# A change to a kernel

A Trainium2 kernel in raw Bass. Each change is traced through the code before it is run; then its result is given, and at the end why.

## The inputs

From the reference program:

~~~python
D_MODEL = 1024
BATCH = 1
SEQ = 128
DEPTH = 1
DEC_BATCH = 1
DEC_SEQ = 256
PAST_LEN = 128
GRID_W = 64
FOURIER_WIDTH = D_MODEL
N_FOURIER_GROUPS = 8
FOURIER_GROUP_DIM = FOURIER_WIDTH // N_FOURIER_GROUPS
N_RET_HEADS = D_MODEL // 256
RET_HEAD_DIM = 128
RET_WIDTH = N_RET_HEADS * RET_HEAD_DIM
CHUNK = 128
IN_WIDTH = FOURIER_WIDTH + 4 * RET_WIDTH + 2 * D_MODEL
N_EXPERTS = 64
N_EXPERT_GROUPS = 8
TOPK_GROUPS = 4
TOP_K = 8
EXPERT_DIM = 256
SHARED_DIM = 256
ROUTED_SCALE = 2.5
ROPE_BASE = 10000.0
EPS = 1e-6
kernel_name = 'hybrid_fnet_retention_moe_diffusion_step'
_drawn_inputs = setup_inputs
def setup_inputs(seed: int = 0) -> dict:
    key = jax.random.key(seed)
    ks = jax.random.split(key, 32)
    f32 = jnp.float32
    n = lambda i, shape, s: jax.random.normal(ks[i], shape, f32) * s
    gam = 1.0 - 2.0 ** (-5.0 - jnp.arange(N_RET_HEADS, dtype=f32))
    decay0 = jnp.log(gam) - jnp.log1p(-gam)
    st_shape = (DEC_BATCH, DEPTH, N_RET_HEADS, RET_HEAD_DIM, RET_HEAD_DIM)
    return {
        'x_prompt': n(0, (BATCH, SEQ, D_MODEL), 1.0),
        'x_sample': n(1, (DEC_BATCH, DEC_SEQ, D_MODEL), 1.0),
        'state_ret_fwd': n(2, st_shape, 0.5),
        'state_ret_bwd': n(3, st_shape, 0.5),
        'c': n(4, (DEC_BATCH, D_MODEL), 1.0),
        'c_ctx': n(5, (D_MODEL,), 1.0),
        'w_ada': n(6, (DEPTH, D_MODEL, 6 * D_MODEL), 0.5 * D_MODEL ** -0.5),
        'b_ada': n(7, (DEPTH, 6 * D_MODEL), 0.02),
        'norm1_g': 1.0 + n(8, (DEPTH, D_MODEL), 0.01),
        'norm2_g': 1.0 + n(9, (DEPTH, D_MODEL), 0.01),
        'w_in': n(10, (DEPTH, D_MODEL, IN_WIDTH), D_MODEL ** -0.5),
        'ret_decay_fwd': decay0[None] + n(11, (DEPTH, N_RET_HEADS), 0.01),
        'ret_decay_bwd': decay0[None] + n(12, (DEPTH, N_RET_HEADS), 0.01),
        'ret_gn_g': 1.0 + n(13, (DEPTH, RET_WIDTH), 0.01),
        'w_four_out': n(14, (DEPTH, FOURIER_WIDTH, D_MODEL), FOURIER_WIDTH ** -0.5),
        'w_ret_out': n(15, (DEPTH, RET_WIDTH, D_MODEL), RET_WIDTH ** -0.5),
        'w_out': n(16, (DEPTH, D_MODEL, D_MODEL), D_MODEL ** -0.5),
        'w_router': n(17, (DEPTH, D_MODEL, N_EXPERTS), D_MODEL ** -0.5),
        'router_bias': n(18, (DEPTH, N_EXPERTS), 0.01),
        'w_exp_gate': n(19, (DEPTH, N_EXPERTS, D_MODEL, EXPERT_DIM), D_MODEL ** -0.5),
        'w_exp_up': n(20, (DEPTH, N_EXPERTS, D_MODEL, EXPERT_DIM), D_MODEL ** -0.5),
        'w_exp_down': n(21, (DEPTH, N_EXPERTS, EXPERT_DIM, D_MODEL), EXPERT_DIM ** -0.5),
        'w_shared_gate': n(22, (DEPTH, D_MODEL, SHARED_DIM), D_MODEL ** -0.5),
        'w_shared_up': n(23, (DEPTH, D_MODEL, SHARED_DIM), D_MODEL ** -0.5),
        'w_shared_down': n(24, (DEPTH, SHARED_DIM, D_MODEL), SHARED_DIM ** -0.5),
        'final_norm_g': 1.0 + n(25, (D_MODEL,), 0.01),
    }
def setup_inputs(seed=0):
    import zlib
    import numpy as np
    out = dict(_drawn_inputs(seed))
    spreads = {}
    factors = {'state_ret_fwd': 5.785,
     'state_ret_bwd': 4.86,
     'norm1_g': 5.297,
     'norm2_g': 3.075,
     'ret_gn_g': 6.639,
     'final_norm_g': 5.604}
    for name, (base, spread) in spreads.items():
        noise = np.random.default_rng([zlib.crc32(name.encode()), seed]).standard_normal(out[name].shape)
        drawn = base * np.exp(spread * noise) if base else spread * noise
        out[name] = __import__('jax').numpy.asarray(drawn.astype(out[name].dtype))
    for name, factor in factors.items():
        out[name] = (out[name] * factor).astype(out[name].dtype)
    return out
~~~

## The kernel

This version passes the check below. Parts that the changes do not touch are left out, as marked.

~~~python
import numpy as np
import concourse.bass as bass
from concourse import mybir
from concourse.alu_op_type import AluOpType as ALU
from contextlib import ExitStack
F32 = mybir.dt.float32
BF16 = mybir.dt.bfloat16
I32 = mybir.dt.int32
ACT = mybir.ActivationFunctionType
AX = mybir.AxisListType
P = 128
D = 1024
KC = D // P
CTX, LAT = 128, 256
T = CTX + LAT
TT = T // P
HC, HL = CTX // 2 + 1, LAT // 2 + 1
# ... lines 18 to 43 left out
NOVER = (T - SLOTS) // FSLOTS
# ... lines 45 to 47 left out
def constants():
    a = np.arange
    parts = {}
    parts["ident"] = np.eye(P)
# ... lines 52 to 54 left out
    n = (CTX * P) ** -0.5
# ... lines 56 to 72 left out
    parts["token"] = np.tile(a(T)[None] - T, (P, 1))
# ... lines 74 to 76 left out
    cols = [p + 1, p + 1 + P, LAT - p, LAT - P - p, CTX - 1 - p, p,
# ... lines 78 to 81 left out
    for k in ["ident", "cols"] + [k for k in parts if k not in ("ident", "cols")]:
# ... lines 83 to 93 left out
PLACES = (("ada2", 0), ("ada3", 1), ("win0", 2), ("ada0", 3), ("ada1", 4), ("win1", 5), ("win2", 0), ("win3", 1), ("win4", 2),
          ("win5", 3), ("win6", 4), ("four0", 5), ("ada4", 0), ("ada5", 1), ("win7", 2), ("four1", 3), ("ada8", 4), ("ada9", 5),
          ("win8", 0), ("ret", 1), ("ada6", 2), ("ada7", 3), ("win9", 4), ("ada10", 5), ("out0", 0), ("ada11", 3), ("out1", 2))
PIECES = [name for name, _ in PLACES]
PLACE = dict(PLACES)
HELD = {name: [n for n in PIECES[:i] if PLACE[n] == PLACE[name]] for i, name in enumerate(PIECES)}
# ... lines 100 to 108 stand in the diff
            out.extend([(f"ce{j - 1}", "V"), (f"co{j - 1}", "A")])
    for n, eng in (("q", "V"), ("k", "V"), ("v", "A"), ("sw", "A")):
        out.append((f"{n}0", eng))
        if n == "q":
            out.extend([("ce3", "V"), ("co3", "A")])
        out.extend((f"{n}{t}", eng) for t in range(1, TT))
    for t in range(TT):
        out.extend([(f"qT{t}", "A"), (f"kT{t}", "V")])
    out.extend([("state0", "A"), ("state1", "A"), ("sc_ctx", "V")])
    out.extend((f"sc_lat{h}", "V") for h in range(H))
    out.append(("o0", "V"))
    for t in (1, 2):
        out.extend([(f"o{t}", "V"), (f"cross_f{t}", "V"), (f"cross_b{t}", "V")])
    for m in range(KC):
        out.extend([(f"gf{m}", "A"), (f"fo{m}", "V")])
        if m == 5:
            out.extend((f"retT{t}", "V") for t in range(TT))
        if m == 4:
            out.append(("g1s", "V"))
    for m in range(KC):
        out.append((f"gr{m}", "A"))
        if m == 5:
            out.append(("sh2s", "V"))
        out.append((f"ro{m}", "V"))
        if m == 1:
            out.append(("sc2s", "V"))
    def turned(t):
        return [(f"h2T{t}0", "A"), (f"h2T{t}1", "V")]
    def back(t):
        return [(f"back{t}0", "A"), (f"back{t}1", "V")]
    out.extend([("mix00", "V"), ("mix01", "V"), ("mix10", "V"), ("g2s", "V"), ("mix11", "V")])
    out.extend(turned(0) + [("mix20", "V")] + turned(1) + back(0) + [("logitsT0", "A"), ("mix21", "V")])
    out.extend(back(1) + [("logitsT1", "A"), ("sg0", "G"), ("logits0", "A"), ("logits1", "A")] + turned(2))
    out.extend([("su0", "S"), ("logitsT2", "A"), ("sg1", "G"), ("logits2", "A"), ("su1", "S")] + back(2) + [("sg2", "G")])
    out.extend([("rank", "V"), ("count", "V"), ("su2", "S"), ("shT0", "A"), ("rankT", "A"), ("shT1", "A"), ("shT2", "A"),
                ("slots0", "V"), ("slots1", "V"), ("sd00", "V"), ("sd01", "V"), ("start", "V"), ("sd10", "V"), ("sd11", "V"),
                ("items", "V"), ("shift", "V"), ("tokens0a", "A"), ("tokens0b", "A"), ("rank_f", "V"), ("expert_f", "V"), ("sd20", "V"), ("sd21", "V")])
# ... lines 146 to 151 left out
LAST_READ = {f"ada{i}": f"{name}{i % 2}" for name, i0 in (("sh1", 0), ("sc1", 2)) for i in (i0, i0 + 1)}
LAST_READ |= {f"ada{i}": f"{name}s" for name, i0 in (("g1", 4), ("sh2", 6), ("sc2", 8), ("g2", 10)) for i in (i0, i0 + 1)}
LAST_READ |= {"win0": "ush", "win1": "u12", "win2": "q2", "win3": "k2", "win4": "v2", "win5": "sw2", "win6": "gf3",
              "four0": "fo3", "win7": "gf7", "four1": "fo7", "win8": "gr3", "win9": "gr7", "ret": "ro7",
              "out0": "mix20", "out1": "mix21"}
def trunk_kernel(nc, A, outs, consts, dists):
    y_prompt, y_sample, new_f, new_b = outs
    ctx = ExitStack()
    with ctx:
# ... lines 161 to 165 left out
        hT = sb("hT", [P, KC, T])
        U = sb("U", [P, 3072])
        Fm = sb("Fm", [P, 3072])
        VG = sb("VG", [P, 3072])
        QK = sb("QK", [P, 3072])
# ... lines 171 to 177 left out
        condr = sb("condr", [P, KC, 32])
# ... lines 179 to 188 left out
        h2_rows = nc.dram_tensor("h2_rows", [T, ROW], F32, kind="Internal").ap()
        sems = {}
        def sem(name):
            if name not in sems:
                sems[name] = ctx.enter_context(nc.semaphore(name))
            return sems[name]
# ... lines 195 to 197 left out
        ident = const("ident")
# ... lines 199 to 205 left out
        v_nat = VG[:, 0:1536].rearrange("p (t n) -> p t n", t=TT)
        g_nat = VG[:, 1536:3072].rearrange("p (t n) -> p t n", t=TT)
# ... lines 208 to 211 left out
        halves_of = VG[:, 0:8 * HALF].rearrange("p (b g n) -> p b g n", b=2, g=2)
        lg = small[:, 0:8]
        pw = small[:, 8:32].rearrange("p (c h) -> p c h", c=6)
        ssq = small[:, 32:35]
# ... lines 216 to 218 left out
        s8 = small[:, 56:136].rearrange("p (n c) -> p n c", c=8)
# ... lines 220 to 223 left out
        shift_col = small[:, 200:216].rearrange("p (k c) -> p k c", c=2)
        gain_in = small[:, 216:224]
        scale_in = small[:, 224:232]
        shift_in = small[:, 232:240]
        vectors = AB1[0:3 * KC, 0:P]
        x_hat = U[:, :].rearrange("p (t d) -> p t d", t=TT)
        hT_scaled = Fm[:, :].rearrange("p (k t) -> p k t", k=KC)
# ... lines 231 to 245 left out
        tmpg = S0f[:, 0:2 * T].rearrange("p (b t) -> p b t", b=2)
        state_sb = MB[:, :].rearrange("p (d h e) -> p d h e", d=2, h=H)
        shT_sb = MB[:, 0:768].rearrange("p (t j q) -> p t j q", t=TT, j=2)
        row_1 = {"sc1": QK[:, 0:1024], "sh1": QK[:, 1024:2048]}
        junk = {1: VG[:, 2048:3072], 2: VG[:, 2048:3072], 3: QK[:, 0:1024]}
# ... lines 251 to 262 left out
        g1_rows = rows_of(VG, 0)
        g2_rows = rows_of(U, 0)
        HN = [VG[:, 0:1024], VG[:, 1024:2048], VG[:, 2048:3072]]
# ... lines 266 to 268 left out
        hTf = hT[:, :, :].rearrange("p k t -> p (k t)")
        y_sum = hTf.rearrange("p (t n d) -> p t n d", t=TT, n=2)
        xg = [VG[:, 1920:1920 + ROW], QK[:, 0:ROW]]
        xT = QK[:, 2048:3072].rearrange("p (k s) -> p k s", k=KC)
        sg = VG[:, 0:256]
        hid = VG[:, 256:512]
        hidT = VG[:, 512:768].rearrange("p (j s) -> p j s", j=2)
        picked = VG[:, 768:768 + T]
        slotT = VG[:, 1152:1152 + KEEP * T // 2].bitcast(BF16).rearrange("p (n t) -> p n t", n=KEEP)
        slotT_next = U[:, 2624:2624 + T].bitcast(BF16).rearrange("p (h t) -> p h t", h=2)
        slotT_half = MB[:, 0:2 * T].bitcast(BF16).rearrange("p (n t) -> p n t", n=DUOS + 1)
        expert_of = S0f[:, E:E * (DUOS + 1)].rearrange("p (n e) -> p n e", n=DUOS)
        expert_next = VG[:, 1920 + ROW:1920 + ROW + E]
# ... lines 282 to 293 left out
        rankT = U[0:E, 2048:2048 + T]
        rankT_bf = U[0:E, 2048 + T:2048 + T + T // 2].bitcast(BF16)
        rank_f = MB[:, 768:768 + T // 2].bitcast(BF16)
        expert_f = S0f[:, 0:E]
        logitsT = AB1[:, 1024:1024 + T]
# ... lines 299 to 325 left out
        def piece_landed(eng, name):
            eng.wait_ge(sem(f"piece_slot{PLACE[name]}"), 16 * (len(HELD[name]) + 1))
# ... lines 328 to 331 left out
        def emptied(eng, name):
            eng.wait_ge(sem(f"emptied_{TILES[TILE_AT[name]][1]}"), TURN[name])
# ... lines 334 to 355 left out
            src = w_ed[row:row + P, :] if isinstance(row, int) else w_ed[bass.ds(row, P), :]
            sp.dma_start(w[:, 2 * CELL:3 * CELL], src).then_inc(sem(landed), 16)
        def pieces_done(sp, lo, hi):
            for place in range(lo // PIECE, (hi - 1) // PIECE + 1):
                computed(sp, LAST_READ[[name for name, at in PLACES if at == place][-1]])
        @block.sync
# ... lines 362 to 368 stand in the diff
                if name == "win1":
                    sp.dma_start(C[:, NFIRST:NCONST], consts[:, NFIRST:NCONST]).then_inc(sem("consts_in"), 16)
                dst = piece(name).rearrange("p (k n) -> p k n", k=KC)
                if HELD[name]:
                    computed(sp, LAST_READ[HELD[name][-1]])
                landed = sem(f"piece_slot{PLACE[name]}")
# ... lines 375 to 445 left out
        def gather(pool, n, k, landed):
            stand_alone(pool, "pool_passed")
            pool.indirect_dma_start(xg[n], None, h2_rows, bass.IndirectOffsetOnAxis(idx[:, k:k + 1], 0),
                                    bounds_check=T - 1, oob_is_err=False).then_inc(sem(landed), 16)
        @block.gpsimd
        def _(pool):
# ... lines 452 to 459 left out
            computed(pool, "ushT")
# ... lines 461 to 469 left out
            def store_row(name):
                emptied(pool, f"{name}s")
# ... lines 472 to 480 left out
            emptied(pool, "state1")
# ... lines 482 to 484 left out
            emptied(pool, "sc_lat3")
# ... lines 486 to 498 left out
            for t in range(TT):
                emptied(pool, f"back{t}0")
                emptied(pool, f"back{t}1")
# ... lines 502 to 526 left out
        def _(pe):
            mm = nc.tensor.matmul
            turn = [0]
            def bank(name):
                n = TILE_AT[name]
                assert n == turn[0], (name, TILES[turn[0]])
                turn[0] += 1
                if n >= BANKS:
                    before, eng = TILES[n - BANKS]
                    pe.wait_ge(sem(f"emptied_{eng}"), TURN[before])
                return ps[n % BANKS]
            def done(ins):
                ins.then_inc(sem("tile_done"), 1)
            def row_sums(name, i, parts=(0, 1)):
                for j in parts:
                    w = piece(f"ada{i + j}").rearrange("p (k n) -> p k n", k=KC)
                    o = bank(f"{name}{j}")
                    piece_landed(pe, f"ada{i + j}")
                    for k in range(KC):
                        q = k % 4 * 32
                        ins = mm(o[q:q + 32, :], condr[:, k, :], w[:, k, :], start=(k < 4), stop=(k >= KC - 4))
                    done(ins)
            def row_turned(name, j):
                emptied(pe, f"{name}{j}")
                o = bank(f"{name}t{j}")
                for k in range(4):
                    ins = nc.tensor.transpose(o[:, k * P:(k + 1) * P], row_1[name][:, (4 * j + k) * P:(4 * j + k + 1) * P], ident)
                done(ins)
            def turned_1(k):
                o = bank(f"h1T{k}")
                for t in range(TT):
                    ins = nc.tensor.transpose(o[:, t * P:(t + 1) * P], x_hat[:, t, k * P:(k + 1) * P], ident)
                done(ins)
# ... lines 560 to 573 stand in the diff
                o = bank(tile)
                for k in range(KC):
                    ins = mm(o[:, :], h[:, k, t * P:(t + 1) * P], w[:, k, :], start=(k == 0), stop=(k == KC - 1))
                done(ins)
            def features(tile, w, m, rhs, kc):
                o = bank(tile)
                for k in range(kc):
                    ins = mm(o[:, 0:T], w[:, k, m * P:(m + 1) * P], rhs[:, k, :], start=(k == 0), stop=(k == kc - 1))
                done(ins)
            win0, win1 = piece("win0"), piece("win1")
            piece_landed(pe, "win0")
            o = bank("u00")
            for k in range(KC):
# ... lines 587 to 613 stand in the diff
                o = bank(f"pos{g}")
                lat, ctx_part = const("dft_lat"), const("dft_ctx")
                for c in range(2):
                    mm(o[:, 0:2 * HL], u_nat[:, 1 + c, g * P:(g + 1) * P], lat[:, c * 2 * HL:(c + 1) * 2 * HL], start=(c == 0), stop=(c == 1))
                done(mm(o[:, 2 * HL:2 * HALF], u_nat[:, 0, g * P:(g + 1) * P], ctx_part, start=True, stop=True))
            def channels(j):
                emptied(pe, f"pos{2 * j}")
                emptied(pe, f"pos{2 * j + 1}")
                if j < 2:
                    pe.wait_ge(sem("pos_shifted"), 2 * (j + 1))
                for n, name in enumerate(("ce", "co")):
                    o = bank(f"{name}{j}")
                    done(mm(o[:, 0:2 * HALF].rearrange("p (g n) -> p g n", g=2), const("dft_chan")[:, n * P:(n + 1) * P],
                            halves_of[:, j % 2, :, n * HALF:(n + 1) * HALF], start=True, stop=True))
            pe.wait_ge(sem("consts_in"), 16)
            emptied(pe, "u12")
# ... lines 630 to 634 left out
            for i, name in enumerate(("q", "k", "v", "sw")):
                piece_landed(pe, f"win{2 + i}")
                for t in range(TT):
                    projected(f"{name}{t}", piece(f"win{2 + i}"), hT, t)
                    if name == "q" and t == 0:
                        channels(3)
            for t in range(TT):
                for name, nat in (("q", q_nat), ("k", k_nat)):
                    if t:
                        pe.wait_ge(sem(f"{name}_rotated"), t)
                    else:
                        emptied(pe, f"{name}0")
                    o = bank(f"{name}T{t}")
                    for h in range(H):
                        ins = nc.tensor.transpose(o[:, h * P:(h + 1) * P], nat[:, t, h * P:(h + 1) * P], ident)
                    done(ins)
            emptied(pe, "v2")
            for d in range(2):
                pe.wait_ge(sem("kw_ready"), d + 1)
                o = bank(f"state{d}")
                for h in range(H):
                    ins = mm(o[:, h * P:(h + 1) * P], kw[:, d, h * P:(h + 1) * P], v_nat[:, 0, h * P:(h + 1) * P], start=True, stop=True)
                done(ins)
            emptied(pe, "qT2")
            emptied(pe, "kT2")
            o = bank("sc_ctx")
            for h in range(H):
                ins = mm(o[:, h * P:(h + 1) * P], kT[:, h, 0:P], qT[:, h, 0:P], start=True, stop=True)
            done(ins)
            for h in range(H):
                o = bank(f"sc_lat{h}")
                for j in range(2):
                    ins = mm(o[:, j * LAT:(j + 1) * LAT], kT[:, h, (1 + j) * P:(2 + j) * P], qT[:, h, CTX:T], start=True, stop=True)
                done(ins)
            emptied(pe, "sc_ctx")
            o = bank("o0")
            for h in range(H):
                ins = mm(o[:, h * P:(h + 1) * P], sc_sb[:, 4, h * P:(h + 1) * P], v_nat[:, 0, h * P:(h + 1) * P], start=True, stop=True)
            done(ins)
            pe.wait_ge(sem("state_in"), 32)
            for t in (1, 2):
                o = bank(f"o{t}")
                for h in range(H):
                    emptied(pe, f"sc_lat{h}")
                    for j in range(2):
                        ins = mm(o[:, h * P:(h + 1) * P], sc_sb[:, h, j * LAT + (t - 1) * P:j * LAT + t * P],
                                 v_nat[:, 1 + j, h * P:(h + 1) * P], start=(j == 0), stop=(j == 1))
                done(ins)
                for d, name in ((0, "cross_f"), (1, "cross_b")):
                    o = bank(f"{name}{t}")
                    for h in range(H):
                        ins = mm(o[:, h * P:(h + 1) * P], qT[:, h, t * P:(t + 1) * P], S0[:, d, h, :], start=True, stop=True)
                    done(ins)
            def row_of(name):
# ... lines 689 to 693 left out
                for q in range(4):
                    ins = mm(o[q * 32:(q + 1) * 32, :], cols[:, 11:12].broadcast_to([P, 32]), parts[q], start=True, stop=(bias is None))
                if bias is not None:
                    for q in range(4):
                        ins = mm(o[q * 32:(q + 1) * 32, :], cols[0:1, 11:12].broadcast_to([1, 32]), bias[:, q % 2 * 512:(q % 2 + 1) * 512],
                                 start=False, stop=True)
                done(ins)
            emptied(pe, "ce3")
            for m in range(KC):
                i = m // 4
                if m % 4 == 0:
                    piece_landed(pe, f"win{6 + i}")
                    piece_landed(pe, f"four{i}")
                features(f"gf{m}", piece(f"win{6 + i}").rearrange("p (k n) -> p k n", k=KC), m % 4, hT, KC)
                features(f"fo{m}", piece(f"four{i}").rearrange("p (k n) -> p k n", k=KC), m % 4, fmixT, G)
                if m == 5:
                    for t in range(TT):
                        pe.wait_ge(sem("ret_ready"), t + 1)
                        o = bank(f"retT{t}")
                        for h in range(H):
                            ins = nc.tensor.transpose(o[:, h * P:(h + 1) * P], g_nat[:, t, h * P:(h + 1) * P], ident)
                        done(ins)
                if m == 4:
                    row_of("g1")
            for m in range(KC):
                i = m // 4
                if m % 4 == 0:
                    piece_landed(pe, f"win{8 + i}")
                features(f"gr{m}", piece(f"win{8 + i}").rearrange("p (k n) -> p k n", k=KC), m % 4, hT, KC)
                if m == 0:
                    piece_landed(pe, "ret")
                    emptied(pe, "retT2")
# ... lines 726 to 731 left out
            def mixed(t, parts):
                for n in parts:
                    w = piece(f"out{n}").rearrange("p (k n) -> p k n", k=KC)
                    piece_landed(pe, f"out{n}")
                    o = bank(f"mix{t}{n}")
                    for k in range(KC):
                        if t == 0 and n == 0 and k == KC - 1:
                            pe.wait_ge(sem("merged"), KC)
                        ins = mm(o[:, :], mergedT[:, k, t * P:(t + 1) * P], w[:, k, :], start=(k == 0), stop=(k == KC - 1))
                    done(ins)
            def turned_2(t):
                pe.wait_ge(sem("normed2_low"), t + 1)
                for half in range(2):
# ... lines 745 to 747 left out
                    for k in range(4):
                        ins = nc.tensor.transpose(o[:, k * P:(k + 1) * P], x_turn[t][:, half * 4 + k, :], ident)
                    done(ins)
            def turned_back(t):
                emptied(pe, f"h2T{t}0")
                emptied(pe, f"h2T{t}1")
                for half in range(2):
                    o = bank(f"back{t}{half}")
                    for k in range(4):
                        ins = nc.tensor.transpose(o[:, k * P:(k + 1) * P], hT[:, half * 4 + k, t * P:(t + 1) * P], ident)
                    done(ins)
            def logits_T(t):
                emptied(pe, f"h2T{t}0")
                emptied(pe, f"h2T{t}1")
                pe.wait_ge(sem("router_in"), 32)
                o = bank(f"logitsT{t}")
                for k in range(KC):
                    q = k % 2 * E
                    ins = mm(o[q:q + E, 0:P], wr[:, k, :], hT[:, k, t * P:(t + 1) * P], start=(k < 2), stop=(k >= KC - 2))
                done(ins)
            def logits(t):
                emptied(pe, f"logitsT{t}")
                o = bank(f"logits{t}")
                done(mm(o[:, 0:E], logitsT[:, t * P:(t + 1) * P], const("ident_pair"), start=True, stop=True))
            def shared_hidden(tile, w, t):
                pe.wait_ge(sem("shared_in"), 64)
                o = bank(f"{tile}{t}")
                for k in range(KC):
                    ins = mm(o[:, 0:ED], hT[:, k, t * P:(t + 1) * P], w[:, k, :], start=(k == 0), stop=(k == KC - 1))
                done(ins)
            def shared_down(t, n):
                emptied(pe, f"shT{t}")
                o = bank(f"sd{t}{n}")
                for j in range(2):
                    ins = mm(o[:, :], shT_sb[:, t, j, :], sd_w[j][:, n * 512:(n + 1) * 512], start=(j == 0), stop=(j == 1))
                done(ins)
            def shared_T(t):
                emptied(pe, f"su{t}")
                o = bank(f"shT{t}")
                for j in range(2):
                    ins = nc.tensor.transpose(o[:, j * P:(j + 1) * P], s_hid[t][:, j:ED:2], ident)
                done(ins)
# ... lines 790 to 812 left out
            def spread_rows(o, table, at, n, rows):
                m = P // n
                for i in range(n):
                    k = table.shape[0]
                    ins = mm(o[i * m:(i + 1) * m, 0:rows.shape[1]], table[:, at + i:at + i + 1].broadcast_to([k, m]), rows, start=True, stop=True)
                return ins
            def slots_ring(p):
                done(spread_rows(bank(f"slots{p}"), ident_bf, 2 * p, 2, rankT_bf))
# ... lines 821 to 823 left out
            for t in range(TT):
                for u in range(t + 1):
                    ins = mm(o[:, t * E:(t + 1) * E], cbf[:, 0 if u == t else 1, :], sel_bf[:, u, :], start=(u == 0), stop=(u == t))
            done(ins)
            o = bank("count")
            for t in range(TT):
                ins = mm(o[0:E, 0:1], sel_bf[:, t, :], cbf[:, 1, 0:1], start=(t == 0), stop=(t == TT - 1))
            done(ins)
# ... lines 832 to 835 left out
            for t in range(TT):
                ins = nc.tensor.transpose(o[0:E, t * P:(t + 1) * P], r_rank[:, t, :], ident)
            done(ins)
# ... lines 839 to 847 left out
            done(mm(o[0:E, 0:1], cbf[0:E, 0, 0:E], further_bf[0:E, :], start=True, stop=True))
# ... lines 849 to 852 left out
            mm(o[0:1, 0:P], cols[0:E, 8:9], mine, start=True, stop=True)
            mm(o[0:1, P:2 * P], cols[0:E, 11:12], mine, start=True, stop=True)
            done(mm(o[0:1, 2 * P:2 * P + 1], cols[0:E, 11:12], further_n, start=True, stop=True))
            done(mm(bank("shift")[:, 0:1], ahead, cols[0:E, 11:12], start=True, stop=True))
            def tokens(n, lo, hi):
                for k in range(4):
                    ins = nc.tensor.transpose(lo[:, k * P:(k + 1) * P], xg[n][:, k * P:(k + 1) * P], ident)
                first = ins
                for k in range(4, KC):
                    ins = nc.tensor.transpose(hi[:, (k - 4) * P:(k - 3) * P], xg[n][:, k * P:(k + 1) * P], ident)
# ... lines 863 to 866 left out
            for ins in tokens(0, lo, hi):
                done(ins)
            done(mm(bank("rank_f")[:, 0:T], mine, rankT, start=True, stop=True))
            done(mm(bank("expert_f")[:, 0:E], mine, ident[0:E, 0:E], start=True, stop=True))
            shared_down(2, 0)
            shared_down(2, 1)
            def last_in(b):
                emptied(pe, TILES[max(n for n in range(len(TILES)) if n % BANKS == b)][0])
            emptied(pe, "tokens0b")
# ... lines 876 to 894 left out
            def gate_up(p):
# ... lines 896 to 902 left out
                for k in range(KC):
                    for n in range(2):
                        ins = mm(ps[0][n * SLOTS:(n + 1) * SLOTS, :], xT[:, k, n * SLOTS:(n + 1) * SLOTS], expert(2 * s + n)[0][:, k, :, :],
                                 start=(k == 0), stop=(k == KC - 1))
                ins.then_inc(sem("gate_up_done"), 1)
            def hidden_T(p):
# ... lines 909 to 914 left out
                for j in range(2):
                    ins = nc.tensor.transpose(ps[1][:, j * P:(j + 1) * P], hid[:, j:ED:2], ident)
                ins.then_inc(sem("hidT_done"), 1)
            def down(p):
# ... lines 919 to 926 left out
                for h in range(2):
                    for j in range(2):
                        for n in range(2):
                            ins = mm(ps[2 + h][n * SLOTS:(n + 1) * SLOTS, :], hidT[:, j, n * SLOTS:(n + 1) * SLOTS],
                                     expert(2 * s + n)[1][:, j, h * 512:(h + 1) * 512], start=(j == 0), stop=(j == 1))
                    ins.then_inc(sem("down_done"), 1)
            def scatter_tile(k, g, banks):
                t, h = g // 2, g % 2
                for n, y in enumerate((y_hi, y_mid, y_lo)):
                    ins = mm(ps[banks[g]][:, :], slotT[:, k, t * P:(t + 1) * P], y[:, h * 512:(h + 1) * 512], start=(n == 0), stop=(n == 2))
# ... lines 937 to 943 left out
            def slots_of_duo(p):
# ... lines 945 to 951 left out
                spread_rows(ps[7], ident, 2 * j, 2, expert_f).then_inc(sem("slots_done"), 1)
# ... lines 953 to 958 left out
            def gate_up_duo(s):
                for k in range(KC):
                    for c in range(4):
                        ins = mm(ps[0][c * FSLOTS:(c + 1) * FSLOTS, 0:ED], xT[:, k, c * FSLOTS:(c + 1) * FSLOTS],
                                 expert(2 * s + c // 2)[0][:, k, c % 2, :], start=(k == 0), stop=(k == KC - 1))
                ins.then_inc(sem("gate_up_done"), 1)
            def down_duo(s):
                for j in range(2):
                    for c in range(4):
                        ins = mm(ps[2][c * FSLOTS:(c + 1) * FSLOTS, :], hidT[:, j, c // 2 * SLOTS:c // 2 * SLOTS + FSLOTS],
                                 expert(2 * s + c // 2)[1][:, j, c % 2 * 512:(c % 2 + 1) * 512], start=(j == 0), stop=(j == 1))
                ins.then_inc(sem("down_done"), 2)
            def scatter_duo_tile(halves, g):
                t, h = g // 2, g % 2
                for n, y in enumerate((y_hi, y_mid, y_lo)):
                    ins = mm(ps[4 + g % 4][:, :], halves[h][:, t * P:(t + 1) * P], y[:, 0:512], start=(n == 0), stop=(n == 2))
# ... lines 975 to 1052 left out
        def _(act):
            chain = [0]
            turns = [0]
            def link(ins):
                chain[0] += 1
                ins.then_inc(sem("act_chain"), 1)
                act.wait_ge(sem("act_chain"), chain[0])
            def tile(name):
                act.wait_ge(sem("tile_done"), TILE_AT[name] + 1)
                return ps[TILE_AT[name] % BANKS]
            def emptied_by(ins, name):
                assert TURN[name] == turns[0] + 1, name
                turns[0] += 1
                ins.then_inc(sem("emptied_A"), 1)
# ... lines 1067 to 1077 stand in the diff
            nc.scalar.mul(x_hat[:, 2, :], x[:, 2, :], rstd[:, 2:3]).then_inc(sem("x_normed_A"), 1)
            act.wait_ge(sem("vectors_ready"), 1)
            for k in range(1, KC, 2):
                o = tile(f"h1T{k}")
                nc.scalar.mul(hT_scaled[:, k, :], o[:, 0:T], gain_in[:, k:k + 1]).then_inc(sem("emptied_M"), 1)
            for k in range(1, KC, 2):
                act.wait_ge(sem("scale_ready"), k // 4 + 1)
                act.wait_ge(sem("emptied_M"), k // 2 + 1)
                nc.scalar.mul(hT_scaled[:, k, 0:CTX], hT_scaled[:, k, 0:CTX], scale_col[:, k, 0:1])
                nc.scalar.mul(hT_scaled[:, k, CTX:T], hT_scaled[:, k, CTX:T], scale_col[:, k, 1:2]).then_inc(sem("scaled_A"), 1)
            def projected(i, t):
                o = tile(f"u{i}{t}")
# ... lines 1090 to 1100 stand in the diff
            def positions(g):
                b, w = g // 2 % 2, g % 2
                o = tile(f"pos{g}")
                if g >= 4:
                    computed(act, f"co{g // 2 - 2}")
                nc.scalar.copy(parts(halves_of[:, b, w, :])[:, :, 0:HL], parts(o[:, 0:2 * HL]))
                emptied_by(nc.scalar.copy(parts(halves_of[:, b, w, :])[:, :, HL:HALF], parts(o[:, 2 * HL:2 * HALF])), f"pos{g}")
            def odd_channels(j):
                if j >= 2:
                    emptied(act, f"ce{j - 2}")
# ... lines 1111 to 1118 left out
            nc.scalar.activation(s8[:, 1, :], s8[:, 0, :], ACT.Exp, scale=-1.0).then_inc(sem("dec_exp"), 1)
            act.wait_ge(sem("dec_u"), 1)
            nc.scalar.activation(s8[:, 3, :], s8[:, 2, :], ACT.Ln).then_inc(sem("dec_ln"), 1)
# ... lines 1122 to 1136 left out
            for t in range(TT):
                act.wait_ge(sem("head_var"), t + 1)
                nc.scalar.activation(hst[:, 3 * t + 1, :], hst[:, 3 * t + 1, :], ACT.Sqrt).then_inc(sem("head_std"), 1)
            for kind in ("gf", "gr"):
                for m in range(KC):
                    n = m + (KC if kind == "gr" else 0)
                    if n >= 2:
                        emptied(act, f"{'fo' if n - 2 < KC else 'ro'}{(n - 2) % KC}")
                    o = tile(f"{kind}{m}")
                    emptied_by(nc.scalar.activation(tmpg[:, m % 2, :], o[:, 0:T], ACT.Sigmoid), f"{kind}{m}")
            def squares(t):
                act.wait_ge(sem("x1_ready"), t + 1)
                nc.scalar.activation(junk[2], x[:, t, :], ACT.Square, accum_out=ssq[:, t:t + 1]).then_inc(sem("ssq2"), 1)
                act.wait_ge(sem("var2"), t + 1)
                nc.scalar.activation(rstd[:, t:t + 1], rstd[:, t:t + 1], ACT.Sqrt).then_inc(sem("std2"), 1)
# ... lines 1152 to 1158 left out
            def turned_2(t):
                o = tile(f"h2T{t}0")
                c = 0 if t == 0 else 1
                for k in range(4):
                    ins = nc.scalar.activation(hT[:, k, t * P:(t + 1) * P], o[:, k * P:(k + 1) * P], ACT.Identity,
# ... lines 1164 to 1174 left out
            def shared_silu(t):
                o = tile(f"sg{t}")
                if t:
                    emptied(act, f"su{t - 1}")
# ... lines 1179 to 1204 left out
            nc.scalar.copy(rankT_bf, o[0:E, 0:T]).then_inc(sem("rankT_ready"), 1)
            emptied_by(nc.scalar.copy(rankT, o[0:E, 0:T]), "rankT")
# ... lines 1207 to 1217 left out
            def turned(p):
# ... lines 1219 to 1241 left out
            for p in range(LAST):
                silu(p)
                turned(p + 1)
# ... lines 1245 to 1249 left out
            def further(q):
# ... lines 1251 to 1254 left out
                turned(p + 1)
            further_rounds(act, further)
            for t in range(TT):
                act.wait_ge(sem("x2_ready"), t + 1)
                nc.scalar.activation(junk[3], x[:, t, :], ACT.Square, accum_out=ssq[:, t:t + 1]).then_inc(sem("ssq3"), 1)
                act.wait_ge(sem("var3"), t + 1)
                nc.scalar.activation(rstd[:, t:t + 1], rstd[:, t:t + 1], ACT.Sqrt).then_inc(sem("std3"), 1)
        @block.vector
        def _(dve):
# ... lines 1264 to 1266 left out
            def link(ins):
                chain[0] += 1
                ins.then_inc(sem("vec_chain"), 1)
                dve.wait_ge(sem("vec_chain"), chain[0])
# ... lines 1271 to 1277 left out
            def weighed(name, j, c):
# ... lines 1279 to 1281 left out
                piece_landed(dve, f"ada{i + j}")
                link(v.tensor_scalar(part, w[:, 0, :], condr[:, 0, c:c + 1], None, ALU.mult))
                for k in range(1, KC):
                    ins = v.scalar_tensor_tensor(part, w[:, k, :], condr[:, k, c:c + 1], part, ALU.mult, ALU.add)
                    if k < KC - 1:
                        link(ins)
                ins.then_inc(sem(f"{name}_weighed"), 1)
            def row_of(name):
                o = tile(f"{name}s")
                if name == "g1":
                    dve.wait_ge(sem("states_written"), 32)
# ... lines 1293 to 1298 stand in the diff
            v.reciprocal(rstd, rstd).then_inc(sem("rstd1"), 1)
            dve.wait_ge(sem("rstd1"), 1)
            for t in range(2):
                v.tensor_scalar(x_hat[:, t, :], x[:, t, :], rstd[:, t:t + 1], None, ALU.mult).then_inc(sem("x_normed_V"), 1)
            def row_1_copy(name, j):
                o = tile(f"{name}{j}")
                emptied_by(v.tensor_copy(row_1[name][:, j * 512:(j + 1) * 512], o[:, :]), f"{name}{j}")
            def quarters(o, n):
                return o[:, 0:n * P].rearrange("p (k q r) -> p k r q", k=n, q=4)[:, :, 0:2, :]
            def columns_of(name, j, out, base):
                o = tile(f"{name}t{j}")
                some = slice(4 * j, 4 * j + 4)
                emptied_by(v.tensor_reduce(out[:, some, :], quarters(o, 4), AX.X, ALU.add), f"{name}t{j}")
                dve.wait_ge(sem("emptied_V"), turns[0])
                return v.tensor_tensor(out[:, some, :], out[:, some, :], base[:, some].unsqueeze(2).broadcast_to([P, 4, 2]), ALU.add)
            o = tile("cols1")
            emptied_by(v.tensor_copy(small[:, 216:240], o[:, 0:3 * KC]), "cols1")
# ... lines 1316 to 1325 stand in the diff
                for k in range(4 * j, 4 * j + 4, 2):
                    dve.wait_ge(sem("emptied_N"), k // 2 + 1)
# ... lines 1328 to 1343 stand in the diff
            emptied_by(v.tensor_reduce(uf_shift, quarters(o, 4), AX.X, ALU.add), "ushT")
            dve.wait_ge(sem("emptied_V"), turns[0])
            parts = lambda a: a.rearrange("p (s n) -> p s n", s=2)
            def positions(g):
                b, w = g // 2 % 2, g % 2
# ... lines 1349 to 1353 left out
            def mixed_channels(j):
                emptied(dve, f"co{j}")
# ... lines 1356 to 1359 left out
                v.tensor_tensor(into[:, :, CTX:CTX + HL], even[:, :, 0:HL], odd[:, :, 0:HL], ALU.subtract)
                v.tensor_tensor(into[:, :, 0:HC], even[:, :, HL:HALF], odd[:, :, HL:HALF], ALU.subtract)
                v.tensor_tensor(into[:, :, T - 1:CTX + HL - 1:-1], even[:, :, 1:HL - 1], odd[:, :, 1:HL - 1], ALU.add)
                emptied_by(v.tensor_tensor(into[:, :, CTX - 1:HC - 1:-1], even[:, :, HL + 1:HALF - 1], odd[:, :, HL + 1:HALF - 1], ALU.add), f"ce{j}")
            def shifted_mean(j):
                emptied(dve, f"pos{2 * j + 1}")
                dve.wait_ge(sem("emptied_V"), TURN[f"pos{2 * j}"])
                for c, at, size in ((1, 0, LAT), (0, HL, CTX)):
# ... lines 1368 to 1377 left out
            link(v.tensor_scalar(s8[:, 1, :], dec, -1.0, None, ALU.mult))
            v.tensor_tensor(s8[:, 0, :], dec, s8[:, 1, :], ALU.max).then_inc(sem("dec_abs"), 1)
            dve.wait_ge(sem("dec_exp"), 1)
            v.tensor_scalar(s8[:, 2, :], s8[:, 1, :], 1.0, None, ALU.add).then_inc(sem("dec_u"), 1)
            dve.wait_ge(sem("dec_u"), 1)
            link(v.tensor_scalar(s8[:, 4, :], s8[:, 2, :], -1.0, None, ALU.add))
            link(v.tensor_scalar(s8[:, 5, :], s8[:, 4, :], 0.0, None, ALU.is_equal))
            link(v.tensor_tensor(s8[:, 4, :], s8[:, 4, :], s8[:, 5, :], ALU.add))
            link(v.reciprocal(s8[:, 6, :], s8[:, 4, :]))
            link(v.tensor_tensor(s8[:, 5, :], s8[:, 5, :], s8[:, 1, :], ALU.mult))
            dve.wait_ge(sem("dec_ln"), 1)
            link(v.tensor_tensor(s8[:, 7, :], s8[:, 3, :], s8[:, 1, :], ALU.mult))
            link(v.tensor_tensor(s8[:, 7, :], s8[:, 7, :], s8[:, 6, :], ALU.mult))
            link(v.tensor_tensor(s8[:, 7, :], s8[:, 7, :], s8[:, 5, :], ALU.add))
            link(v.tensor_scalar(s8[:, 8, :], dec, 0.0, None, ALU.min))
            link(v.tensor_tensor(lg, s8[:, 8, :], s8[:, 7, :], ALU.subtract))
# ... lines 1394 to 1404 left out
            v.tensor_copy(cbf[:, 0, :], const("before")).then_inc(sem("cbf_ready"), 1)
            v.memset(cbf[:, 1, :], 1.0).then_inc(sem("cbf_ready"), 1)
            v.tensor_copy(ident_bf[:, :], ident[0:E, 0:E]).then_inc(sem("cbf_ready"), 1)
# ... lines 1408 to 1446 left out
            for t in range(TT):
# ... lines 1448 to 1468 left out
                if t == 0:
                    emptied(dve, "sw2")
                v.tensor_tensor(g_nat[:, t, :], g_nat[:, t, :], ow, ALU.mult).then_inc(sem("ret_ready"), 1)
                dve.wait_ge(sem("ret_ready"), t + 1)
            for m in range(KC):
                o = tile(f"fo{m}")
                dve.wait_ge(sem("emptied_A"), TURN[f"gf{m}"])
                ins = v.tensor_tensor(mergedT[:, m, :], o[:, 0:T], tmpg[:, m % 2, :], ALU.mult)
# ... lines 1477 to 1485 left out
            for m in range(KC):
# ... lines 1487 to 1490 left out
                ins = v.tensor_tensor(work[:, 0:T], o[:, 0:T], tmpg[:, m % 2, :], ALU.mult)
                emptied_by(ins, f"ro{m}")
                dve.wait_ge(sem("emptied_V"), turns[0])
                v.tensor_tensor(mergedT[:, m, :], mergedT[:, m, :], work[:, 0:T], ALU.add).then_inc(sem("merged"), 1)
# ... lines 1495 to 1515 left out
            def norm_2(t):
                dve.wait_ge(sem("ssq2"), t + 1)
                r = rstd[:, t:t + 1]
                v.tensor_scalar(r, ssq[:, t:t + 1], 1.0 / D, EPS, ALU.mult, ALU.add).then_inc(sem("var2"), 1)
# ... lines 1520 to 1528 left out
            def turned_2(t):
                o = tile(f"h2T{t}1")
                c = 0 if t == 0 else 1
                for k in range(4):
                    ins = v.tensor_scalar(hT[:, 4 + k, t * P:(t + 1) * P], o[:, k * P:(k + 1) * P],
# ... lines 1534 to 1609 left out
            def shared_hidden(t):
                o = tile(f"su{t}")
                emptied(dve, f"sg{t}")
# ... lines 1613 to 1625 left out
            def picks(p, k, slotT_k, o_rank, slot_col):
                v.tensor_scalar(slotT_k, o_rank, cols[:, slot_col:slot_col + 1], None, ALU.is_equal).then_inc(sem("slot_found"), 1)
                dve.wait_ge(sem("slot_found"), p + 1)
                v.scalar_tensor_tensor(picked, slotT_k, 1.0, const("token"), ALU.mult, ALU.mult, accum_out=idx_f[:, k:k + 1]).then_inc(sem("token_ready"), 1)
                dve.wait_ge(sem("token_ready"), p + 1)
                v.tensor_scalar(idx[:, k:k + 1], idx_f[:, k:k + 1], float(T), None, ALU.add).then_inc(sem("slots_ready"), 1)
# ... lines 1632 to 1645 left out
            for p in range(2):
                o_rank = tile(f"slots{p}")
                picks(p, p, slotT[:, p, :], o_rank[:, 0:T], 6)
# ... lines 1649 to 1721 left out
            def picks_of_duo(p, k, halves, onehot):
# ... lines 1723 to 1725 left out
                for h in range(2):
                    v.tensor_scalar(halves[h], ps[6][:, 0:T], cols[:, 12 + h:13 + h], None, ALU.is_equal).then_inc(sem("half_found"), 1)
# ... lines 1728 to 1730 left out
            def weights_of_duo(p, b, onehot):
                v.scalar_tensor_tensor(picked[:, 0:E], xg[b][:, D:ROW], 1.0, onehot, ALU.mult, ALU.mult, accum_out=cw[:, 0:1]).then_inc(sem("weights_ready"), 2)
# ... lines 1733 to 1794 left out
            def final_norm(t):
                dve.wait_ge(sem("ssq3"), t + 1)
                v.tensor_scalar(rstd[:, t:t + 1], ssq[:, t:t + 1], 1.0 / D, EPS, ALU.mult, ALU.add).then_inc(sem("var3"), 1)
# ... lines 1798 to 1829 left out
~~~

## The check

Each version is built for the chip and then run in the instruction-level simulator with its race detector on. The run must end, and the outputs must be finite and agree with the reference within bounds. A version can fail by a data race, a semaphore race, a deadlock, NaN or inf, wrong values, a read of memory that it has not written, or a refusal by the build. The simulator fills memory that was never written with NaN and refuses most reads of bytes that still belong to an earlier tile.

## Change 1, to the kernel above

~~~diff
--- before.py
+++ after.py
@@ -100,9 +100,9 @@
 def psum_tiles():
     out = []
     h1 = [(f"h1T{k}", "M" if k % 2 else "N") for k in range(KC)]
-    out.extend([("cols1", "V"), ("sc10", "V")] + h1 + [("sc1t0", "V"), ("sc11", "V"), ("sc1t1", "V")])
-    out.extend([("u00", "A"), ("sh10", "V"), ("sh11", "V"), ("u01", "A"), ("sh1t0", "V"), ("sh1t1", "V"), ("u02", "A"),
-                ("ush", "V"), ("u10", "A"), ("ushT", "V"), ("u11", "A"), ("u12", "A")])
+    out.extend([("cols1", "V")] + h1 + [("sc10", "V"), ("sc11", "V"), ("sc1t0", "V"), ("sc1t1", "V")])
+    out.extend([("u00", "A"), ("u01", "A"), ("sh10", "V"), ("u02", "A"), ("sh11", "V"), ("sh1t0", "V"), ("sh1t1", "V"),
+                ("u10", "A"), ("ush", "V"), ("u11", "A"), ("ushT", "V"), ("u12", "A")])
     for j in range(4):
         out.extend([(f"pos{2 * j}", "V"), (f"pos{2 * j + 1}", "A")])
         if j:
@@ -362,7 +362,7 @@
         def _(sp):
             sp.dma_start(cond[:, 0, :], A["c_ctx"].rearrange("(p k) -> p k", p=P)).then_inc(sem("cond_in"), 16)
             sp.dma_start(cond[:, 1, :], A["c"].rearrange("o (p k) -> (o p) k", p=P)).then_inc(sem("cond_in"), 16)
-            sp.dma_start(x[:, 0, :], A["x_prompt"][0, :, :]).then_inc(sem("x_in"), 16)
+            sp.dma_start(x[:, 0, :], A["x_prompt"][0, :, :]).then_inc(sem("x0_in"), 16)
             sp.dma_start(x[:, 1:3, :], A["x_sample"][0, :, :].rearrange("(t p) d -> p t d", p=P)).then_inc(sem("x_in"), 16)
             sp.dma_start(C[:, 0:NFIRST], consts[:, 0:NFIRST]).then_inc(sem("ident_in"), 16)
             for name in PIECES:
@@ -560,14 +560,13 @@
             pe.wait_ge(sem("ident_in"), 16)
             pe.wait_ge(sem("vectors_in"), 48)
             done(nc.tensor.transpose(bank("cols1")[:, 0:3 * KC], vectors, ident[0:3 * KC, 0:3 * KC]))
-            pe.wait_ge(sem("cond_ready"), 2)
-            row_sums("sc1", 2, (0,))
             pe.wait_ge(sem("x_normed_V"), 2)
             pe.wait_ge(sem("x_normed_A"), 1)
             for k in range(KC):
                 turned_1(k)
+            pe.wait_ge(sem("cond_ready"), 2)
+            row_sums("sc1", 2)
             row_turned("sc1", 0)
-            row_sums("sc1", 2, (1,))
             row_turned("sc1", 1)
             def projected(tile, w, h, t):
                 w = w.rearrange("p (k n) -> p k n", k=KC)
@@ -587,27 +586,30 @@
                 pe.wait_ge(sem("scaled_A" if k % 2 else "scaled_V"), k // 2 + 1)
                 ins = mm(o[:, :], hT_scaled[:, k, 0:P], win0.rearrange("p (k n) -> p k n", k=KC)[:, k, :], start=(k == 0), stop=(k == KC - 1))
             done(ins)
-            row_sums("sh1", 0)
             projected("u01", win0, hT_scaled, 1)
+            row_sums("sh1", 0, (0,))
+            projected("u02", win0, hT_scaled, 2)
+            row_sums("sh1", 0, (1,))
             row_turned("sh1", 0)
             row_turned("sh1", 1)
-            projected("u02", win0, hT_scaled, 2)
-            pe.wait_ge(sem("shift_ready"), 1)
+            piece_landed(pe, "win1")
+            o = bank("u10")
+            for k in range(KC):
+                pe.wait_ge(sem("shifted_A" if k % 2 else "shifted_V"), k // 2 + 1)
+                ins = mm(o[:, :], hT[:, k, 0:P], win1.rearrange("p (k n) -> p k n", k=KC)[:, k, :], start=(k == 0), stop=(k == KC - 1))
+            done(ins)
+            pe.wait_ge(sem("shift_ready"), 3)
             o = bank("ush")
             for k in range(KC):
                 q = k % 4 * 32
                 ins = mm(o[q:q + 32, :], shift_rep[:, k, :], win0.rearrange("p (k n) -> p k n", k=KC)[:, k, :], start=(k < 4), stop=(k >= KC - 4))
             done(ins)
-            piece_landed(pe, "win1")
-            pe.wait_ge(sem("shifted_V"), 4)
-            pe.wait_ge(sem("shifted_A"), 4)
-            projected("u10", win1, hT, 0)
+            projected("u11", win1, hT, 1)
             emptied(pe, "ush")
             o = bank("ushT")
             for g in range(4):
                 ins = nc.tensor.transpose(o[:, g * P:(g + 1) * P], shift_row[:, g * P:(g + 1) * P], ident)
             done(ins)
-            projected("u11", win1, hT, 1)
             projected("u12", win1, hT, 2)
             def positions(g):
                 b, w = g // 2 % 2, g % 2
@@ -1067,11 +1069,15 @@
             act.wait_ge(sem("cond_in"), 32)
             for c in range(2):
                 nc.scalar.activation(condr[:, :, c::2], cond[:, c, :].unsqueeze(2).broadcast_to([P, KC, 16]), ACT.Silu).then_inc(sem("cond_ready"), 1)
-            act.wait_ge(sem("x_in"), 32)
-            for t in range(TT):
-                if t:
-                    act.wait_ge(sem("ssq1"), t)
-                nc.scalar.activation(junk[1], x[:, t, :], ACT.Square, accum_out=ssq[:, t:t + 1]).then_inc(sem("ssq1"), 1)
+            act.wait_ge(sem("cond_ready"), 2)
+            nc.scalar.activation(s8[:, 0, 0:1], condr[:, 0, 0:1], ACT.Square).then_inc(sem("act_passed"), 1)
+            act.wait_ge(sem("act_passed"), 1)
+            nc.scalar.activation(s8[:, 0, 0:1], s8[:, 0, 0:1], ACT.Sqrt).then_inc(sem("act_passed"), 1)
+            act.wait_ge(sem("x0_in"), 16)
+            nc.scalar.activation(junk[1], x[:, 0, :], ACT.Square, accum_out=ssq[:, 0:1]).then_inc(sem("ssq1"), 1)
+            act.wait_ge(sem("x_in"), 16)
+            act.wait_ge(sem("ssq1"), 1)
+            nc.scalar.activation(junk[1], x[:, 1, :], ACT.Square, accum_out=ssq[:, 1:2]).then_inc(sem("ssq1"), 1)
             act.wait_ge(sem("var1"), 1)
             nc.scalar.activation(rstd, rstd, ACT.Sqrt).then_inc(sem("std1"), 1)
             act.wait_ge(sem("rstd1"), 1)
@@ -1090,11 +1096,11 @@
                 emptied_by(nc.scalar.copy(u_nat[:, t, i * 512:(i + 1) * 512], o[:, :]), f"u{i}{t}")
             projected(0, 0)
             projected(0, 1)
-            act.wait_ge(sem("shift_ready"), 1)
+            projected(0, 2)
             for k in range(1, KC, 2):
+                act.wait_ge(sem("shift_ready"), k // 4 + 1)
                 nc.scalar.activation(hT[:, k, 0:CTX], hT_scaled[:, k, 0:CTX], ACT.Identity, bias=shift_col[:, k, 0:1])
                 nc.scalar.activation(hT[:, k, CTX:T], hT_scaled[:, k, CTX:T], ACT.Identity, bias=shift_col[:, k, 1:2]).then_inc(sem("shifted_A"), 1)
-            projected(0, 2)
             for t in range(TT):
                 projected(1, t)
             parts = lambda a: a.rearrange("p (s n) -> p s n", s=2)
@@ -1293,6 +1299,8 @@
                 if name == "sh2":
                     dve.wait_ge(sem("g1_stored"), 16)
                 emptied_by(v.tensor_copy(SECTION[name][2], o[:, :]), f"{name}s")
+            dve.wait_ge(sem("x_in"), 16)
+            v.scalar_tensor_tensor(VG[:, 1024:2048], x[:, 2, :], 1.0, x[:, 2, :], ALU.mult, ALU.mult, accum_out=ssq[:, 2:3]).then_inc(sem("ssq1"), 1)
             dve.wait_ge(sem("ssq1"), TT)
             v.tensor_scalar(rstd, ssq, 1.0 / D, EPS, ALU.mult, ALU.add).then_inc(sem("var1"), 1)
             dve.wait_ge(sem("std1"), 1)
@@ -1316,10 +1324,11 @@
             dve.wait_ge(sem("emptied_V"), turns[0])
             v.tensor_scalar(scale_in, scale_in, 1.0, None, ALU.add).then_inc(sem("vectors_ready"), 1)
             dve.wait_ge(sem("vectors_ready"), 1)
-            row_1_copy("sc1", 0)
             for k in range(0, KC, 2):
                 o = tile(f"h1T{k}")
                 v.tensor_scalar(hT_scaled[:, k, :], o[:, 0:T], gain_in[:, k:k + 1], None, ALU.mult).then_inc(sem("emptied_N"), 1)
+            row_1_copy("sc1", 0)
+            row_1_copy("sc1", 1)
             def scaled(j):
                 columns_of("sc1", j, scale_col, scale_in).then_inc(sem("scale_ready"), 1)
                 dve.wait_ge(sem("scale_ready"), j + 1)
@@ -1328,16 +1337,16 @@
                     v.tensor_scalar(hT_scaled[:, k, 0:CTX], hT_scaled[:, k, 0:CTX], scale_col[:, k, 0:1], None, ALU.mult)
                     v.tensor_scalar(hT_scaled[:, k, CTX:T], hT_scaled[:, k, CTX:T], scale_col[:, k, 1:2], None, ALU.mult).then_inc(sem("scaled_V"), 1)
             scaled(0)
-            row_1_copy("sc1", 1)
             scaled(1)
             row_1_copy("sh1", 0)
             row_1_copy("sh1", 1)
-            link(columns_of("sh1", 0, shift_col, shift_in))
-            link(columns_of("sh1", 1, shift_col, shift_in))
+            for j in range(2):
+                columns_of("sh1", j, shift_col, shift_in).then_inc(sem("shift_ready"), 1)
+                dve.wait_ge(sem("shift_ready"), j + 1)
+                for k in range(4 * j, 4 * j + 4, 2):
+                    v.tensor_scalar(hT[:, k, 0:CTX], hT_scaled[:, k, 0:CTX], shift_col[:, k, 0:1], None, ALU.add)
+                    v.tensor_scalar(hT[:, k, CTX:T], hT_scaled[:, k, CTX:T], shift_col[:, k, 1:2], None, ALU.add).then_inc(sem("shifted_V"), 1)
             v.tensor_copy(shift_rep.rearrange("p k (r c) -> p k r c", c=2), shift_col.unsqueeze(2).broadcast_to([P, KC, 16, 2])).then_inc(sem("shift_ready"), 1)
-            for k in range(0, KC, 2):
-                v.tensor_scalar(hT[:, k, 0:CTX], hT_scaled[:, k, 0:CTX], shift_col[:, k, 0:1], None, ALU.add)
-                v.tensor_scalar(hT[:, k, CTX:T], hT_scaled[:, k, CTX:T], shift_col[:, k, 1:2], None, ALU.add).then_inc(sem("shifted_V"), 1)
             o = tile("ush")
             emptied_by(v.tensor_copy(shift_row, o[:, :]), "ush")
             o = tile("ushT")
~~~

### Trace

1. Hunks in order.
- `psum_tiles`: the sc1 tiles move behind h1T; the u0, sh1, u1, ush and ushT tiles are reordered (PSUM bank turns, TURN counts).
- sync: the x[:, 0, :] load now increments `x0_in`; the load of x[:, 1:3, :] keeps `x_in`.
- PE head: both sc1 row sums follow the eight `turned_1(k)`, and `cond_ready` is waited there.
- PE body: u01, sh10, u02, sh11, sh1t0, sh1t1, u10 (per-k shifted waits), ush (`shift_ready` 3), u11, ushT, u12.
- ACT head: a Square and a Sqrt on s8[:, 0, 0:1] (`act_passed`), then Squares of x tiles 0 and 1 only (`ssq1`, junk[1]).
- ACT shift: `projected(0, 2)` comes earlier; the wait becomes `shift_ready` k // 4 + 1.
- DVE head: the sum of squares of x tile 2 into VG[:, 1024:2048] and ssq[:, 2:3], with an increment of `ssq1`.
- DVE sc1: both row copies follow the h1T loop.
- DVE shift: shift columns and even-k shifts are done by halves, and `shift_rep` last.

2. Does PE request tiles in the listed order, as the assert in `bank` demands? List: cols1, h1T0..7, sc10, sc11, sc1t0, sc1t1, u00, u01, sh10, u02, sh11, sh1t0, sh1t1, u10, ush, u11, ushT, u12. PE: cols1, eight h1T, `row_sums("sc1", 2)` gives sc10 and sc11, two turns, u00, u01, sh10, u02, sh11, sh1t0, sh1t1, u10, ush, u11, ushT, u12. Equal. DVE empties cols1, sc10, sc11, sc1t0, sc1t1, sh10, sh11, sh1t0, sh1t1, ush, ushT, the order of the V tags. ACT empties u00, u01, u02, u10, u11, u12, the order of the A tags.

3. Can bank reuse close a cycle? The definition of BANKS is left out; the skill's PSUM has 8 banks, so 8 is assumed. h1T7 (index 8) waits cols1. sc10 (9) waits h1T0, sc11 (10) h1T1, sc1t0 (11) h1T2, sc1t1 (12) h1T3, u00 (13) h1T4, u01 (14) h1T5, sh10 (15) h1T6, u02 (16) h1T7, sh11 (17) sc10, sh1t0 (18) sc11, sh1t1 (19) sc1t0, u10 (20) sc1t1, ush (21) u00, u11 (22) u01, ushT (23) sh10, u12 (24) u02. DVE drains all even h1T before `row_1_copy("sc1", 0)`, and ACT drains all odd h1T before its scale loop. Each tile waited on is drained before anything its PE successor produces, so no cycle appears.

4. Can the shift stage stall? ACT now does u00, u01, u02 and then the shift. PE issues u02 without needing a shift. DVE raises `shift_ready` to 1 and 2 after sh1t0 and sh1t1, and to 3 with `shift_rep`. PE's u10 needs `shifted_A` and `shifted_V` up to 4 each; these depend on `shift_ready` 2 only. ACT k = 1, 3 waits 1; k = 5, 7 waits 2. ush waits 3, behind the `shift_rep` copy. All `shift_ready` increments come from DVE, each of the first two followed by a wait, so no second engine mixes there.

5. Are u11 and u12 covered? They read hT for all k in columns of t = 1, 2. Each `shifted_*` increment sits on the CTX:T write of its k, after the 0:CTX write on the same FIFO engine, and PE has waited all eight in u10. Closed.

6. Weight pieces: ada0, ada1, win0 and win1 are first tenants of places 3, 4, 2 and 5. The next tenants wait `LAST_READ` of ada2 (sc10), ada3 (sc11), win0 (ush), ada0 (sh10). Sync issues in list order, and everything PE needs up to ush precedes win2, so these waits do not block it.

7. New scalar warm-up: Square reads condr[:, 0, 0:1] after `cond_ready` 2, writes s8, and Sqrt reads it after `act_passed` 1. The bytes are written before they are read. The later users of s8 on DVE come after waits on ACT results such as `std1`, issued behind this Sqrt. Whether `act_passed` is used in the left-out lines cannot be told.

8. x loads: ACT waits `x0_in` 16 for tile 0 and `x_in` 16 for tile 1; DVE waits `x_in` 16 for tile 2. One DMA now feeds each semaphore in the printed lines, so 16 means all data landed. DVE's own read of x tile 0 comes after `ssq1` 3 and `rstd1`, behind ACT's wait on `x0_in`.

9. New DVE operand legality: two fp32 SBUF inputs on the same partitions, output VG[:, 1024:2048], accumulator ssq[:, 2:3]. junk[1] is VG[:, 2048:3072], so the two scratch regions are disjoint. The form with accum_out already appears in `picks`. Legal.

10. Who increments `ssq1`? ACT: `nc.scalar.activation(junk[1], x[:, 0, :], ...).then_inc(sem("ssq1"), 1)`, then tile 1. DVE: `v.scalar_tensor_tensor(VG[:, 1024:2048], ...).then_inc(sem("ssq1"), 1)`. The full-count wait `dve.wait_ge(sem("ssq1"), TT)` needs all three, so it is unambiguous.

11. The intermediate wait is `act.wait_ge(sem("ssq1"), 1)` before the second Square. Previously only ACT raised `ssq1`, so value 1 meant the first Square had completed. Is DVE's increment ordered behind that Square? The printed DVE gate is `dve.wait_ge(sem("x_in"), 16)`, which concerns only the second x DMA. ACT's first Square hangs on `x0_in` and on its earlier Silu and warm-up chain. The two DMAs are separate, and the Trainium skill on DMA says completion is not FIFO per issuing engine. Nothing printed makes DVE wait for ACT there; the instructions before it on DVE are partly left out, but the wait of step 10 comes only afterwards.

12. By hand: `x_in` reaches 16 while ACT is still in the warm-up or the first Square. DVE finishes tile 2, `ssq1` = 1. ACT passes `wait_ge(ssq1, 1)` on DVE's increment, and the second Square may be issued with the first not known complete, both writing junk[1]. In the other order ACT's increment meets the wait. So value 1 can be met by either of two unordered increments from different engines. The values in junk[1] are unused, so the numbers would probably survive; the semaphore discipline does not. The double write of junk[1] then also loses its ordering, a data-race companion of the same cause.

13. Forecast: tile order, bank turns, shift counts and piece reuse hold. The fault is the shared `ssq1`: the wait for 1 on ACT can be met by DVE's increment instead of ACT's own. It is present on every schedule as an unordered pair of increments, and precedes the possible race on junk[1]. A semaphore race is expected first.

Verdict before the run: it fails with a semaphore race (chance of passing: 8 in 100).

### Result

The version failed with a semaphore race.

~~~text
SemaphoreRace: Activation (I-5289) waits for semaphore $196 ssq1 >= 1, which can be met by Activation (I-5286) (incremented it to 1) and also by DVE (I-6239) (incremented it to 2): on hardware the wait may pass after either.
~~~

## Trying a fix

Steps 11 and 12 found it: Activation I-5289 is the second Square, I-5286 the first, and DVE I-6239 the tile 2 sum of squares. A repair can keep DVE's increment off `ssq1`. DVE alone consumes that completion before `var1`, so its own chain can carry it.

~~~diff
--- before.py
+++ after.py
@@ -1301,6 +1301,6 @@
                 emptied_by(v.tensor_copy(SECTION[name][2], o[:, :]), f"{name}s")
             dve.wait_ge(sem("x_in"), 16)
-            v.scalar_tensor_tensor(VG[:, 1024:2048], x[:, 2, :], 1.0, x[:, 2, :], ALU.mult, ALU.mult, accum_out=ssq[:, 2:3]).then_inc(sem("ssq1"), 1)
-            dve.wait_ge(sem("ssq1"), TT)
+            link(v.scalar_tensor_tensor(VG[:, 1024:2048], x[:, 2, :], 1.0, x[:, 2, :], ALU.mult, ALU.mult, accum_out=ssq[:, 2:3]))
+            dve.wait_ge(sem("ssq1"), TT - 1)
             v.tensor_scalar(rstd, ssq, 1.0 / D, EPS, ALU.mult, ALU.add).then_inc(sem("var1"), 1)
             dve.wait_ge(sem("std1"), 1)
~~~

`ssq1` now has only ACT increments: the wait for 1 orders the two Squares, and DVE waits for 2. `link` makes DVE wait for its own tile 2 result before it reads `ssq`, with the count kept in `chain`. A left-out wait for 3 on `ssq1`, or for 32 on `x_in`, would now deadlock, and a left-out fixed count on `vec_chain` would shift. Both are unlikely; a fault hidden so far in the reordered stages weighs more. Chance of passing: 80 in 100.

The patched version passed the check.

The run confirms that `ssq1` raised by ACT alone, with DVE's completion on `vec_chain`, passes the check in the simulator; the patched version was not run on a chip. The patch cures the fault and keeps the tile 2 sum on DVE. It gives up nothing: `link` waits where DVE had to wait for that sum anyway. The forecast's left-out waits on `ssq1`, `x_in` and `vec_chain` were guesses, and none of them failed the run.

## Why change 1 failed

For a wait for at least a count, an increment that it did not count is safe when it is ordered after the wait or after the increments that the wait counted. DVE's was ordered after neither. The message shows the case, and the rule is how the check judges such waits. Before the change ACT alone raised `ssq1`, and each increment was waited for before the next.

On a chip, harm is unlikely (not run): an early pass exposes only two ACT writes of `junk[1]`, scratch that nothing printed reads as data, on a queue the Trainium skill calls strict FIFO, and `rstd` still waits for all three increments.

The trace in hindsight. The forecast was right. Steps 10 to 12 decided it, and they hold. The bank indices of step 3 recount correctly up to u12 at index 24 waiting for u02 at 16.

Step 3 assumed 8 banks, as `BANKS` is left out, and step 7 left open whether `act_passed` is used elsewhere. The patched version keeps the tile order, the warm-up and the split x loads of the change and passed, so none of them fails the check, though no run tested any of them alone. The possible overlap on `junk[1]` was not reported.

To carry over. When one of several operations that share a counter moves to another engine, check each wait below the full count. If the wait is not meant to count the moved increment and the increments are equal, as here, that increment must be ordered after the wait, or after the increments that the wait counts; otherwise either engine can meet the wait. Where no such order exists, add it or give the moved operation another counter.
